# A change to a kernel

A Trainium2 kernel in raw Bass. Each change is traced through the code before it is run; then its result is given, and at the end why.

## The inputs

From the reference program:

~~~python
D_MODEL = 1024
BATCH = 1
SEQ = 512
DEPTH = 2
N_MEM = 256
EPS = 1e-6
POOL_WINDOWS = (2, 4, 8, 16)
POOL_MAX_W = max(POOL_WINDOWS)
POOL_GROUPS = len(POOL_WINDOWS)
POOL_WIDTH = D_MODEL // 2
POOL_GROUP_DIM = POOL_WIDTH // POOL_GROUPS
SGU_WIDTH = D_MODEL // 2
SGU_GROUPS = 4
SGU_GROUP_DIM = SGU_WIDTH // SGU_GROUPS
SGU_CHUNK = 128
EVEN_IN = POOL_WIDTH + 2 * SGU_WIDTH
DIL_HEADS = 8
DIL_HEAD_DIM = 64
DIL_WIDTH = DIL_HEADS * DIL_HEAD_DIM
DIL_PAIRS = ((128, 1), (512, 4), (2048, 16))
DIL_BLOCK = 128
ROPE_THETA = 500000.0
ROPE_DIM = DIL_HEAD_DIM // 4
RET_HEADS = 4
RET_HEAD_DIM = 128
RET_WIDTH = RET_HEADS * RET_HEAD_DIM
RET_CHUNK = 128
RET_THETA = 10000.0
ODD_SIZES = (DIL_WIDTH, DIL_WIDTH, DIL_WIDTH, RET_WIDTH, RET_WIDTH, RET_WIDTH, RET_WIDTH)
ODD_IN = sum(ODD_SIZES)
XATTN_HEADS = 4
XATTN_HEAD_DIM = D_MODEL // XATTN_HEADS
D_FF = -(-8 * D_MODEL // (3 * 256)) * 256
N_EVEN = (DEPTH + 1) // 2
N_ODD = DEPTH // 2
_drawn_inputs = setup_inputs
def setup_inputs(seed: int = 0) -> dict:
    key = jax.random.key(seed)
    ks = iter(jax.random.split(key, 32))
    f32 = jnp.float32
    def normal(shape, fan_in):
        return jax.random.normal(next(ks), shape, f32) * (fan_in ** -0.5)
    def gain(shape):
        return 1.0 + 0.02 * jax.random.normal(next(ks), shape, f32)
    return {
        "x": jax.random.normal(next(ks), (BATCH, SEQ, D_MODEL), f32),
        "mem": jax.random.normal(next(ks), (BATCH, N_MEM, D_MODEL), f32),
        "even_mix_norm": gain((N_EVEN, D_MODEL)),
        "even_w_in": normal((N_EVEN, D_MODEL, EVEN_IN), D_MODEL),
        "pool_w": normal((N_EVEN, POOL_GROUPS, POOL_GROUP_DIM, POOL_GROUP_DIM), POOL_GROUP_DIM),
        "pool_scale": gain((N_EVEN, POOL_WIDTH)),
        "sgu_norm": gain((N_EVEN, SGU_WIDTH)),
        "sgu_w": normal((N_EVEN, SGU_GROUPS, SGU_CHUNK, SGU_CHUNK), SGU_CHUNK),
        "sgu_b": gain((N_EVEN, SGU_GROUPS, SGU_CHUNK)),
        "even_w_out": normal((N_EVEN, POOL_WIDTH + SGU_WIDTH, D_MODEL), POOL_WIDTH + SGU_WIDTH),
        "odd_mix_norm": gain((N_ODD, D_MODEL)),
        "odd_w_in": normal((N_ODD, D_MODEL, ODD_IN), D_MODEL),
        "odd_w_out": normal((N_ODD, DIL_WIDTH + RET_WIDTH, D_MODEL), DIL_WIDTH + RET_WIDTH),
        "xattn_norm": gain((DEPTH, D_MODEL)),
        "mem_norm": gain((DEPTH, D_MODEL)),
        "xattn_wq": normal((DEPTH, D_MODEL, D_MODEL), D_MODEL),
        "xattn_wkv": normal((DEPTH, D_MODEL, 2 * D_MODEL), D_MODEL),
        "xattn_wo": normal((DEPTH, D_MODEL, D_MODEL), D_MODEL),
        "ffn_norm": gain((DEPTH, D_MODEL)),
        "ffn_w_gate_up": normal((DEPTH, D_MODEL, 2 * D_FF), D_MODEL),
        "ffn_w_down": normal((DEPTH, D_FF, D_MODEL), D_FF),
        "final_norm": gain((D_MODEL,)),
    }
def setup_inputs(seed=0):
    import zlib
    import numpy as np
    out = dict(_drawn_inputs(seed))
    spreads = {}
    factors = {'even_mix_norm': 3.057,
     'pool_scale': 4.463,
     'sgu_norm': 8.0,
     'sgu_b': 6.559,
     'odd_mix_norm': 4.555,
     'xattn_norm': 8.0,
     'mem_norm': 8.0,
     'ffn_norm': 3.24,
     'final_norm': 2.754}
    for name, (base, spread) in spreads.items():
        noise = np.random.default_rng([zlib.crc32(name.encode()), seed]).standard_normal(out[name].shape)
        drawn = base * np.exp(spread * noise) if base else spread * noise
        out[name] = __import__('jax').numpy.asarray(drawn.astype(out[name].dtype))
    for name, factor in factors.items():
        out[name] = (out[name] * factor).astype(out[name].dtype)
    return out
~~~

## The kernel

This version passes the check below. Parts that the changes do not touch are left out, as marked.

~~~python
from contextlib import ExitStack
import numpy as np
import concourse.bass as bass
from concourse import mybir
F32 = mybir.dt.float32
F32R = mybir.dt.float32r
ACT = mybir.ActivationFunctionType
ALU = mybir.AluOpType
AX = mybir.AxisListType
P = 128
D = 1024
S = 512
M = 256
KT = D // P
TT = S // P
MT = M // P
DFF = 2816
FT = DFF // P
EPS = 1e-6
LAYERS = 2
RING = 4
LEAD = 3
UW = 1024
WINDOWS = (2, 4, 8, 16)
PAD = 16
DIL_H, RET_H, X_H = 8, 4, 4
DH = 64
# ... lines 28 to 33 stand in the diff
U_X = 2 * KT
F_DN, F_END = 2 * FT, 2 * FT + 3 * KT
KV_UNIT = (0, U_KV + U_MIX0 + U_X + F_END + U_MIX1)
MIX_UNIT = (U_KV, KV_UNIT[1] - U_MIX1)
X_UNIT = (U_KV + U_MIX0, KV_UNIT[1] + U_KV)
F_UNIT = tuple(u + U_X for u in X_UNIT)
UNITS = F_UNIT[1] + F_END
A_V, A_A, A_U, A_POOL, A_SGU, A_OUT0, A_MIX0 = 0, 4, 8, 12, 16, 20, 28
# ... lines 42 to 52 stand in the diff
X_ORDER = (("xs", 0), ("xs", 1), ("xt", 0), ("xs", 2), ("xt", 1), ("xs", 3), ("xt", 2), ("xt", 3))
def aux_plan():
    who, at = [], {}
    def add(name, s):
        at[name] = len(who)
# ... lines 58 to 60 left out
    for layer in range(LAYERS):
# ... lines 62 to 93 left out
def program(nc, d):
    who, aux_at = aux_plan()
    with ExitStack() as ctx:
        def sem(name):
            return ctx.enter_context(nc.semaphore(name))
# ... lines 99 to 109 stand in the diff
        mem_tok = at("mem_tok", 56, [P, MT, D])
        wsum = at("wsum", 8, [P, 3, PAD + S])
# ... lines 112 to 148 left out
        u_hi = at("u_hi", 88, [P, KT, S], F32R)
        u_lo = at("u_lo", 104, [P, KT, S], F32R)
        y_tok = at("y_tok", 88, [P, TT, D])
        hT = fixed("hT", [P, KT, S])
        raw = fixed("raw", [P, RING, UW])
        w_hi = fixed("w_hi", [P, RING, UW], F32R)
# ... lines 155 to 160 stand in the diff
        warm_w = at("warm_w", 126, [P, P])
        sqsum = fixed("sqsum", [P, S])
        rstd_row = fixed("rstd_row", [P, S])
        rstd_mrow = fixed("rstd_mrow", [P, M])
        ident = fixed("ident", [P, P])
        vecs = fixed("vecs", [P, C_ALL])
# ... lines 167 to 175 left out
        rstd_tok = fixed("rstd_tok", [P, TT])
        rstd_m = fixed("rstd_m", [P, MT])
        rstd_v = fixed("rstd_v", [P, TT])
        nmax = fixed("nmax", [P, 2, TT])
# ... lines 180 to 189 stand in the diff
        raw_in = [sem(f"raw_in{i}") for i in range(RING)]
        hi_ready = sem("hi_ready")
        lo_ready = sem("lo_ready")
        unit_used = sem("unit_used")
        acc_done = sem("acc_done")
        acc_drained = sem("acc_drained")
# ... lines 196 to 231 left out
        win_ready = sem("win_ready")
        win_step = sem("win_step")
# ... lines 234 to 239 stand in the diff
        rot_half = sem("rot_half")
        rot_ready = sem("rot_ready")
        dhi_ready = sem("dhi_ready")
        dlo_ready = sem("dlo_ready")
        dve_step = sem("dve_step")
# ... lines 245 to 255 left out
        def lin(c, i, k):
            return c if i is None else i * k + c
        def aux_free(eng, t):
            if t >= 4:
                w = who[t - 4]
# ... lines 261 to 270 stand in the diff
        def kv_split_due(layer, n):
# ... lines 272 to 287 left out
        def freed_v(t):
# ... lines 289 to 294 stand in the diff
        def rows_used(t, tiles, per=1):
            for j in range(tiles):
                for e in range(per):
                    mid[0] += e < per - 1
                    used.append((e == per - 1, t + j + 1 if e == per - 1 else mid[0]))
# ... lines 300 to 313 left out
        for layer in range(LAYERS):
# ... lines 315 to 320 left out
            else:
# ... lines 322 to 324 left out
                for p in range(DIL_H // 2):
                    for _, c in pair_places(p)[0]:
                        used.append((True, a + B_D + c + 1))
                rows_used(a + B_OUT1, KT)
# ... lines 329 to 335 stand in the diff
        block = ctx.enter_context(nc.Block())
        @block.sync
        def _(sp):
            def mem_part(q):
                sp.dma_start(memT[:, 2 * q:2 * q + 2, :], d["mem_t"][:, 2 * q:2 * q + 2, :]).then_inc(mem_in[q + 1], 16)
            def half_unit(j, e):
                c = slice(e * (UW // 2), (e + 1) * (UW // 2))
                sp.dma_start(raw[:, j, c], d["weights"][j, :, c]).then_inc(raw_in[j] if e else first_in[j], 16)
# ... lines 344 to 364 left out
        def _(act):
            def split(n, i=None):
                if n >= UNITS:
                    return
                s = n % RING
                act.wait_ge(raw_in[s], lin(16 * (n // RING + 1), i, 16))
                if n >= RING:
                    slot_free(act, n - RING, i)
                act.activation(w_hi[:, s, :], raw[:, s, :], ACT.Copy).then_inc(hi_ready, 1)
            def residual(norm, j, gcol, t):
                act.wait_ge(acc_drained, t + 1)
                dst = sqsum[:, :] if j == 0 else tmp[:, j % 2, :]
                if j >= 3:
# ... lines 378 to 384 stand in the diff
                act.activation(mem_hi[:, j, :], memT[:, j, :], ACT.Copy,
                               scale=vecs[:, C_MN + 8 * layer + j:C_MN + 8 * layer + j + 1]).then_inc(mhi_ready, 1)
            def kv_hi_parts(layer, n):
                for o in kv_split_due(layer, n):
                    j = kv_tile_of(layer, o)
                    act.wait_ge(acc_drained, KV_ACC[layer] + o + 1)
                    act.activation(kv_tile(j, xk_hi, xv_hi), kv_tile(j, xk, xv), ACT.Copy).then_inc(kvhi_ready, 1)
            def y_hi_part(j, src, scale=1.0):
                act.activation(y_hi[:, j, :], src, ACT.Copy, scale=scale).then_inc(part_hi, 1)
            act.dma_start(vecs[:, :], d["vecs"]).then_inc(vecs_in, 16)
            act.dma_start(raw[:, 0, 0:UW // 2], d["weights"][0, :, 0:UW // 2]).then_inc(first_in[0], 16)
# ... lines 396 to 483 left out
            def cross_attention(layer):
# ... lines 485 to 523 left out
                parts(2)
                parts(3)
# ... lines 526 to 557 stand in the diff
                        split(u0 + F_DN + 3 * j + e + LEAD)
                    if layer == LAYERS - 1 and j == KT - 1:
# ... lines 560 to 564 left out
            def last_squares(e):
                if e == 0:
                    act.wait_ge(sq_added, (KT - 1) * 5 + KT - 3)
                act.wait_ge(acc_drained, F_ACC[1] + A_DN + KT + e)
                act.activation(tmp[:, 1, half(e)], hT[:, KT - 1, half(e)], ACT.Square).then_inc(sq_ready, 1)
            def last_scale(e):
                act.wait_ge(aux_free_v, freed_v(aux_at["last", e]))
# ... lines 572 to 686 left out
        def _(pool):
# ... lines 688 to 712 left out
            for g, win in enumerate(WINDOWS):
# ... lines 714 to 721 left out
                while width < win:
                    last = 2 * width == win
                    if last and g >= 1:
                        pool.wait_ge(d_ready, g)
                    dst = wsum[:, 2 if last else buf, :]
                    lo = 2 * width - 1
# ... lines 728 to 735 left out
                    src, buf, width = dst, 1 - buf, 2 * width
            for layer in range(LAYERS):
                if layer:
                    add_squares(3)
                    norm_power(3)
                    for r in range(16):
                        dst = rot_tile(r)
# ... lines 743 to 756 left out
        def _(dve):
            chain = [0]
            def step(ins):
                chain[0] += 1
                ins.then_inc(dve_step, 1)
                return chain[0]
            def split(n, i=None):
                if n >= UNITS:
                    return
                s = n % RING
                dve.wait_ge(hi_ready, lin(n + 1, i, RING))
                dve.tensor_tensor(w_lo[:, s, :], raw[:, s, :], w_hi[:, s, :].bitcast(F32), ALU.subtract)\
                    .then_inc(lo_ready, 1)
# ... lines 770 to 778 stand in the diff
                if scale is None:
                    ins = dve.tensor_tensor(y_lo[:, j, :], src, y_hi[:, j, :].bitcast(F32), ALU.subtract)
# ... lines 781 to 784 left out
            def mean_to_var(norm):
                t = aux_at["mean", norm]
                dve.wait_ge(aux_done, t + 1)
                n = step(dve.tensor_reduce(ssq[:, :], auxs[t % 4][:, :].rearrange("p (t f) -> p t f", t=TT), AX.X, ALU.add))
                dve.wait_ge(dve_step, n)
                dve.tensor_scalar(var_e[:, :], ssq[:, :], 1.0 / D, EPS, ALU.mult, ALU.add).then_inc(aux_free_v, 1)
            def make_row(norm):
                t = aux_at["row", norm]
                dve.wait_ge(aux_done, t + 1)
                dve.tensor_copy(rstd_row[:, :], auxs[t % 4][:, :]).then_inc(aux_free_v, 1)
                dve.wait_ge(aux_free_v, freed_v(t))
# ... lines 796 to 973 left out
            def cross_attention(layer):
# ... lines 975 to 1047 left out
                parts(3)
                residual_phase(layer, 3 * layer + 2, a0 + A_O, u0 + KT, 1, C_FN + 8 * layer)
# ... lines 1050 to 1090 stand in the diff
                def rotate(r):
                    dst = rot_tile(r)
# ... lines 1093 to 1099 left out
                def dil_lo_part(r):
                    dve.wait_ge(dhi_ready, r + 1)
                    hi, lo = dil_parts(r)
# ... lines 1103 to 1215 left out
                def head_stats(h):
                    t = a0 + B_R + h
                    dve.wait_ge(acc_done, t + 1)
                    for i in range(TT):
                        n = step(dve.bn_stats(stats[:, i, :], acc(t)[:, i * P:(i + 1) * P]))
                    dve.wait_ge(dve_step, n)
                    for i in range(TT):
                        n = step(dve.bn_aggr(mv[:, h, i, :], stats[:, i, :]))
                    dve.wait_ge(dve_step, n)
                    dve.tensor_scalar(rvar[:, h, :], mv[:, h, :, 1], rcol[:, 1, h:h + 1], None, ALU.add).then_inc(rvar_ready, 1)
                def head_shift(h):
                    dve.wait_ge(rrstd_ready, h + 1)
                    dve.scalar_tensor_tensor(out=rshift[:, h, :], in0=mv[:, h, :, 0], scalar=-1.0, in1=rrstd[:, h, :],
                                             op0=ALU.mult, op1=ALU.mult).then_inc(rshift_ready, 1)
# ... lines 1230 to 1236 stand in the diff
                    y_lo_part(4 + h, tmp[:, 2 + h % 2, :], PHM1 + 5 + h, y_ready)
                for h in range(1, RET_H):
# ... lines 1239 to 1262 left out
        def _(pe):
# ... lines 1264 to 1272 left out
            def rows_unit(n, t, x_h, x_l, i=None, before=None, k0=0, kn=KT, last=True):
                out = accs[t % 4][:, 0:x_h.shape[2]]
                s = n % RING
                weights_in(n, i)
                if k0 == 0:
                    acc_free(t, i)
                for k in range(kn):
                    if before is not None:
                        before(k0 + k)
                    w = slice(k * P, (k + 1) * P)
                    ins = three(out, w_hi[:, s, w], w_lo[:, s, w], x_h[:, k0 + k, :], x_l[:, k0 + k, :],
                                k0 + k == 0, last and k == kn - 1)
                ins.then_inc(acc_done if last else unit_used, 1)
# ... lines 1286 to 1329 left out
            def stats_after(norm, first=0, second=1):
                def f(q):
                    if q == first:
                        mean(norm)
                    if q == second:
                        row(norm)
                return f
            def u_in(norm):
                return lambda k: pe.wait_ge(u_ready, 8 * norm + k + 1)
# ... lines 1339 to 1472 left out
            def last_sum(e, first, squares):
                k = aux_at["mean", 6, e]
                for i in range(2):
                    tok = slice((2 * e + i) * P, (2 * e + i + 1) * P)
                    ins = pe.matmul(auxs[k % 4][:, i:i + 1], squares[:, tok], mean_w[:, :], start=first and i == 0,
                                    stop=not first and i == 1)
                return ins
# ... lines 1480 to 1487 left out
            def last_tile():
                for e in range(2):
                    t = F_ACC[1] + A_DN + KT - 1 + e
                    acc_free(t)
                    for q, kn in enumerate((8, 8, 6)):
# ... lines 1493 to 1502 left out
                        if e == 1 and q == 0:
# ... lines 1504 to 1508 left out
                            last_sum(0, False, tmp[:, 1, :]).then_inc(aux_done, 1)
# ... lines 1510 to 1512 left out
                    ins.then_inc(acc_done, 1)
                last_turn(1)
                pe.wait_ge(sq_ready, 8 * 5 + KT + 1)
                last_sum(1, False, tmp[:, 1, :]).then_inc(aux_done, 1)
# ... lines 1517 to 1540 stand in the diff
                a0, u0 = MIX_ACC[1], MIX_UNIT[1]
                cols_units(u0 + U_DV, a0 + B_V, u_hi, u_lo, TT, before=u_in(3), after=stats_after(3))
# ... lines 1543 to 1696 left out
    count = (past & (dist <= 128)).astype(int) + (past & (dist % 4 == 0)) + (past & (dist % 16 == 0))
# ... lines 1698 to 1714 left out
def weight_units(w):
    def rows(a):
        k, m = a.shape[0] // P, a.shape[1] // P
        return a.reshape(k, P, m, P).transpose(2, 1, 0, 3).reshape(m, P, k * P)
# ... lines 1719 to 1723 left out
    def put(u):
        out[n[0]:n[0] + len(u), :, 0:u.shape[2]] = u
        n[0] += len(u)
# ... lines 1727 to 1729 left out
        for part in parts if layer else parts[::-1]:
            put(part)
    for layer in range(LAYERS):
# ... lines 1733 to 1737 left out
        else:
# ... lines 1739 to 1741 left out
            put(rows(odd[:, 1536:2560]))
            put(rows(odd[:, 3072:3584]))
            put(rows(w["odd_w_out"][0]))
# ... lines 1745 to 1752 stand in the diff
                put(down[j:j + 1, :, e * UW:min((e + 1) * UW, DFF)])
    assert n[0] == UNITS
    return out
def kernel(**inputs):
# ... lines 1757 to 1767 left out
    arrays["vecs"] = np.ascontiguousarray(np.concatenate(
        [columns(w[k]) for k in ("even_mix_norm", "odd_mix_norm", "xattn_norm", "ffn_norm", "mem_norm", "pool_scale")],
        axis=1))
# ... lines 1771 to 1782 left out
~~~

## The check

Each version is built for the chip and then run in the instruction-level simulator with its race detector on. The run must end, and the outputs must be finite and agree with the reference within bounds. A version can fail by a data race, a semaphore race, a deadlock, NaN or inf, wrong values, a read of memory that it has not written, or a refusal by the build. The simulator fills memory that was never written with NaN and refuses most reads of bytes that still belong to an earlier tile. The race detector takes semaphore waits and drains, with what follows from them, as order. Queue order serves between TensorE's matmuls and transposes, except in the row-tile case below; on another engine it does not order a compute instruction's write after an earlier compute instruction's read, whatever the distance. It also counts as data races, when nothing orders them, two engines on one PSUM bank and 32-partition quadrant, reads included; two matmuls from different row tiles of one tiling mode into one bank and quadrant; and two Pool instructions in which different Q7 cores both read or both write the same 16 partitions, the cores being counted from each operand's start partition. A wait on an engine's compute instruction covers its earlier compute instructions. Most reads of SBUF or PSUM bytes last written under another tensor's name are refused, padding included.

## Change 1, to the kernel above

~~~diff
--- before.py
+++ after.py
@@ -28,6 +28,8 @@
 NEG = -1e30
 WARM = 10
 HALVED = 3
+PLAIN = 6
+PAIRS = FT - PLAIN
 U_V, U_A, U_OUT0, U_MIX0 = 0, 4, 12, 20
 U_DV, U_DQK, U_RV, U_RQK, U_RG, U_OUT1, U_MIX1 = 0, 4, 12, 16, 24, 28, 36
 U_KV = 2 * KT
@@ -42,11 +44,22 @@
 B_V, B_QK, B_RV, B_D, B_R, B_OUT1, B_MIX1 = 0, 4, 12, 16, 32, 36, 44
 A_K, A_XV, A_KV = 0, 8, 12
 A_Q, A_XO, A_O, A_X = 0, 8, 16, 24
-A_DN, A_F = 2 * FT, 2 * FT + KT
+A_DN, A_F = 2 * PLAIN, 2 * PLAIN + KT
 KV_ACC = (0, A_KV + A_MIX0 + A_X + A_F + B_MIX1)
 MIX_ACC = (A_KV, KV_ACC[1] - B_MIX1)
 X_ACC = (A_KV + A_MIX0, KV_ACC[1] + A_KV)
 F_ACC = tuple(a + A_X for a in X_ACC)
+STEP_B = {1: 0, 7: 1, 6: 2, 2: 3, 4: 4, 5: 5, 3: 6}
+def pair_steps():
+    steps = [(0, 1), (0, 7)]
+    for q in range(PAIRS):
+        if q + 1 < PAIRS:
+            steps += [(q, 6), (q, 2), (q, 4), (q, 5), (q + 1, 1), (q + 1, 7), (q, 3)]
+        else:
+            steps += [(q, 6), (q, 2), (q, 5), (q, 4), (q, 3)]
+    return steps
+STEP_AT = {step: n + 1 for n, step in enumerate(pair_steps())}
+ACT_ORDER = (0, 1, 2, 6, 7, 8, 3, 4, 5, 9, 10)
 C_EVEN, C_ODD, C_XN, C_FN, C_MN, C_PS, C_ALL = 0, 8, 16, 32, 48, 64, 68
 RET_ORDER = (("rs", 1), ("rs", 2), ("rs", 3), ("rv", 0), ("rv", 1), ("rv", 2), ("rv", 3), ("rt", 0), ("rt", 1),
              ("rt", 2), ("rt", 3))
@@ -99,11 +112,21 @@
         def fixed(name, shape, dt=F32):
             return ctx.enter_context(nc.sbuf_tensor(name, shape, dt))
         base = (nc.sbuf_base + 31) // 32 * 32
-        fixed("arena", [P, 130 * 256])
+        fixed("arena", [P, 136 * 256])
         def at(name, kib, shape, dt=F32):
             return nc.alloc_sbuf_tensor_at(name, shape, dt, offset=int(base + kib * 1024))
-        act_hi = at("act_hi", 0, [P, FT, S], F32R)
-        act_lo = at("act_lo", 44, [P, FT, S], F32R)
+        act_f = at("act_f", 0, [P, FT, S])
+        act_lo = at("act_lo", 0, [P, FT, S], F32R)
+        act_hi = at("act_hi", 44, [P, FT, S], F32R)
+        un = at("un", 12, [P, KT, S])
+        uf_hi = at("uf_hi", 32, [P, KT, S], F32R)
+        uf_lo = at("uf_lo", 48, [P, KT, S], F32R)
+        s_f = [at(f"s_f{e}", 68 - 12 * e, [P, 3, S]) for e in range(2)]
+        s_lo = [at(f"s_lo{e}", 68 - 12 * e, [P, 3, S], F32R) for e in range(2)]
+        s_hi = [at(f"s_hi{e}", 74 - 12 * e, [P, 3, S], F32R) for e in range(2)]
+        b_hi = at("b_hi", 80, [P, 7, 4, S // 2], F32R)
+        b_f = at("b_f", 108, [P, 7, 4, S // 2])
+        b_lo = at("b_lo", 108, [P, 7, 4, S // 2], F32R)
         y_hi = at("y_hi", 0, [P, KT, S], F32R)
         y_lo = at("y_lo", 16, [P, KT, S], F32R)
         x_tok = at("x_tok", 0, [P, TT, D])
@@ -155,6 +178,7 @@
         w_lo = fixed("w_lo", [P, RING, UW], F32R)
         memT = fixed("memT", [P, KT, M])
         tmp = fixed("tmp", [P, 4, S])
+        copy_1, copy_u, copy_7 = tmp[:, 2, 0:S // 2], tmp[:, 2, S // 2:S], tmp[:, 3, 0:S // 2]
         junk = tmp[:, 0:2, :].rearrange("p a b -> p (a b)")
         fin_g = memT[:, 0:KT // 2, :].rearrange("p a b -> p (a b)")
         warm = fixed("warm", [P, 1])
@@ -180,10 +204,10 @@
         psums = fixed("psums", [P, 2, TT])
         pinv = fixed("pinv", [P, 2, TT])
         stats = fixed("stats", [P, TT, 6])
-        mv = fixed("mv", [P, RET_H, TT, 2])
-        rvar = fixed("rvar", [P, RET_H, TT])
-        rrstd = fixed("rrstd", [P, RET_H, TT])
-        rshift = fixed("rshift", [P, RET_H, TT])
+        mv = at("mv", 130, [P, RET_H, TT, 2])
+        rvar = at("rvar", 131, [P, RET_H, TT])
+        rrstd = at("rrstd", 132, [P, RET_H, TT])
+        rshift = at("rshift", 133, [P, RET_H, TT])
         rcol = fixed("rcol", [P, 2, RET_H])
         accs = [ctx.enter_context(nc.psum_tensor(f"acc{i}", [P, 512], F32)) for i in range(4)]
         auxs = [ctx.enter_context(nc.psum_tensor(f"aux{i}", [P, 512], F32)) for i in range(4)]
@@ -234,6 +258,20 @@
         d_ready = sem("d_ready")
         silu_ready = sem("silu_ready")
         prod_ready = sem("prod_ready")
+        scaled_ready = sem("scaled_ready")
+        norm_ready = sem("norm_ready")
+        b_ready = sem("b_ready")
+        bhi_ready = sem("bhi_ready")
+        blo_ready = sem("blo_ready")
+        s3_ready = sem("s3_ready")
+        s_ready = sem("s_ready")
+        shi_ready = sem("shi_ready")
+        slo_ready = sem("slo_ready")
+        product_done = sem("product_done")
+        copied = sem("copied")
+        quarter_ready = sem("quarter_ready")
+        gate_ready = sem("gate_ready")
+        up_ready = sem("up_ready")
         ahi_ready = sem("ahi_ready")
         act_ready = sem("act_ready")
         shifted = sem("shifted")
@@ -261,10 +299,10 @@
                 eng.wait_ge(aux_free_v if w == "v" else aux_free_a, who[:t - 3].count(w))
         def slot_free(eng, n, i=None):
             ends, count = used[n]
-            eng.wait_ge(acc_done if ends else unit_used, lin(count, i, RING))
+            eng.wait_ge(product_done if ends is None else acc_done if ends else unit_used, lin(count, i, RING))
         PHX, PHM1 = (8, 24), 16
         XMAX, DMAX = (0, 2 * X_H + TT * DIL_H), 2 * X_H
-        SILU = (0, FT + RET_H)
+        SILU = (0, PLAIN + RET_H)
         ROUND = {0: 1, 1: 3, 2: 4, 3: 5, 4: 6, 5: 7, 6: 8}
         def kv_tile_of(layer, o):
             return o if layer else (KT + o if o < 2 * MT else o - 2 * MT)
@@ -289,6 +327,29 @@
             return who[:t + 1].count("v")
         def freed_a(t):
             return who[:t + 1].count("a")
+        def product_at(layer, q, m):
+            return len(STEP_AT) * layer + STEP_AT[q, m]
+        def copy_at(layer, q, m):
+            return 3 * (PAIRS * layer + q) + {1: 1, 7: 2, 6: 3}[m]
+        def quarter_at(layer, q, c):
+            return 3 * (PAIRS * layer + q) + {11: 1, 21: 2, 22: 3}[c]
+        def third_at(layer, q, n):
+            return 3 * (PAIRS // 2 * layer + q // 2) + n
+        def pair_unit(layer, q):
+            return F_UNIT[layer] + 2 * PLAIN + 2 * q
+        def pair_cols(ring, layer, q):
+            n = pair_unit(layer, q) % RING
+            return ring[:, n:n + 2, :]
+        def region_a(q):
+            return accs[2 * (q % 2)][:, 0:S // 2]
+        def region_c(q):
+            return accs[2 * (q % 2)][:, S // 2:S]
+        def region_e(q):
+            return accs[2 * (q % 2) + 1][:, 0:S // 2]
+        def b_raw(m):
+            if m in (1, 2, 3):
+                return un[:, 0 if m == 1 else 4:4 if m == 1 else 8, half(0 if m < 3 else 1)]
+            return b_f[:, STEP_B[m], :, :]
         def half(e):
             return slice(e * (S // 2), (e + 1) * (S // 2))
         used, mid = [], [0]
@@ -329,7 +390,10 @@
                 kv_used(1)
             rows_used(X_ACC[layer] + A_Q, KT)
             rows_used(X_ACC[layer] + A_O, KT)
-            rows_used(F_ACC[layer], 2 * FT)
+            rows_used(F_ACC[layer], 2 * PLAIN)
+            for q in range(PAIRS):
+                used.append((None, product_at(layer, q, 2)))
+                used.append((None, product_at(layer, q, 4)))
             rows_used(F_ACC[layer] + A_DN, KT, 3)
         assert len(used) == UNITS
         mem_rows = d["mem"].rearrange("a (t p) n -> p (a t) n", p=P)
@@ -378,7 +442,8 @@
                     act.wait_ge(sq_added, (KT - 1) * (norm - 1) + j - 2)
                 act.activation(dst, hT[:, j, :], ACT.Square).then_inc(sq_ready, 1)
                 if gcol is not None:
-                    act.activation(u_hi[:, j, :], hT[:, j, :], ACT.Copy, scale=vecs[:, gcol + j:gcol + j + 1])\
+                    dst = uf_hi if norm in (2, 5) else u_hi
+                    act.activation(dst[:, j, :], hT[:, j, :], ACT.Copy, scale=vecs[:, gcol + j:gcol + j + 1])\
                         .then_inc(uhi_ready, 1)
             def mem_hi_part(layer, j):
                 act.wait_ge(mem_piece(j), 16)
@@ -526,32 +591,108 @@
                 out_phase(layer, 3 * layer + 2, u0 + KT, a0 + A_O, C_FN + 8 * layer)
             def ffn(layer):
                 u0, a0 = F_UNIT[layer], F_ACC[layer]
-                pr0 = layer * FT
+                pr0 = layer * PLAIN
                 if layer == LAYERS - 1:
                     act.dma_start(fin_g, d["final_g"]).then_inc(fin_in, 16)
-                def group(g, i=None):
+                def scaled_input():
+                    act.wait_ge(acc_done, a0)
+                    for k in range(KT):
+                        c = C_FN + 8 * layer + k
+                        ins = act.activation(un[:, k, :], hT[:, k, :], ACT.Copy, scale=vecs[:, c:c + 1])
+                        if k % 4 == 3:
+                            ins.then_inc(scaled_ready, 1)
+                def b_hi_part(m):
+                    if m in (1, 2, 3):
+                        act.wait_ge(norm_ready, 2 * layer + (1 if m == 1 else 2))
+                    else:
+                        act.wait_ge(b_ready, 4 * layer + {7: 1, 5: 2, 6: 3, 4: 4}[m])
+                    act.activation(b_hi[:, STEP_B[m], :, :], b_raw(m), ACT.Copy).then_inc(bhi_ready, 1)
+                def pair_hi(q):
+                    n = pair_unit(layer, q)
+                    act.wait_ge(raw_in[n % RING], 16 * (n // RING + 1))
+                    act.wait_ge(s3_ready, PAIRS * layer + q + 1)
+                    slot_free(act, n - RING)
+                    slot_free(act, n + 1 - RING)
+                    act.activation(pair_cols(w_hi, layer, q), pair_cols(raw, layer, q), ACT.Copy).then_inc(hi_ready, 2)
+                def sum_hi(q):
+                    act.wait_ge(s_ready, PAIRS * layer + q + 1)
+                    act.activation(s_hi[q % 2][:, :, :], s_f[q % 2][:, :, :], ACT.Copy).then_inc(shi_ready, 1)
+                def copy_product(q, m):
+                    act.wait_ge(product_done, product_at(layer, q, m))
+                    if q or layer:
+                        act.wait_ge(quarter_ready, quarter_at(layer, q - 1, {1: 11, 6: 21, 7: 22}[m]))
+                    dst, src = {1: (copy_1, region_a(q)), 6: (copy_u, region_a(q)), 7: (copy_7, region_e(q))}[m]
+                    act.activation(dst, src, ACT.Copy).then_inc(copied, 1)
+                def gate_first(q):
+                    act.wait_ge(quarter_ready, quarter_at(layer, q, 11))
+                    act.activation(tmp[:, 0, half(0)], tmp[:, 0, half(0)], ACT.Silu).then_inc(gate_ready, 1)
+                def gate_tile(q):
+                    act.wait_ge(quarter_ready, quarter_at(layer, q, 22))
+                    act.activation(tmp[:, 1, :], tmp[:, 1, :], ACT.Silu, scale=-1.0).then_inc(gate_ready, 1)
+                def gate_second(q):
+                    act.wait_ge(product_done, product_at(layer, q, 3))
+                    act.activation(tmp[:, 0, half(1)], region_a(q), ACT.Silu).then_inc(gate_ready, 1)
+                def act_hi_part(c):
+                    if c < PLAIN // 2:
+                        act.wait_ge(prod_ready, pr0 + 2 * c + 2)
+                    else:
+                        act.wait_ge(up_ready, third_at(layer, 2 * c - PLAIN, 3))
+                    act.activation(act_hi[:, 2 * c:2 * c + 2, :], act_f[:, 2 * c:2 * c + 2, :], ACT.Copy)\
+                        .then_inc(ahi_ready, 1)
+                for f in range(PLAIN):
+                    n = u0 + 2 * f
                     for e in range(2):
-                        pair = 2 * g + e
-                        n = u0 + 4 * g + 2 * e
-                        if g or e:
-                            act.wait_ge(prod_ready, lin(pr0 + pair, i, 2))
-                        split(n + LEAD, i)
-                        if g or e:
-                            idx = pair - 1 if i is None else i * 2 + (pair - 1)
-                            act.activation(act_hi[:, idx, :], tmp[:, 2 + (pair - 1) % 2, :], ACT.Copy)\
-                                .then_inc(ahi_ready, 1)
-                        if not g and not e:
-                            split(n + 1 + LEAD)
-                        act.wait_ge(acc_drained, lin(a0 + 2 * pair + 1, i, 4))
-                        act.activation(tmp[:, e, :], tmp[:, e, :], ACT.Silu).then_inc(silu_ready, 1)
-                        if g or e:
-                            split(n + 1 + LEAD, i)
-                group(0)
-                group(1)
-                with act.Fori(0, FT // 2 - 2) as i:
-                    group(2, i)
-                act.wait_ge(prod_ready, pr0 + FT)
-                act.activation(act_hi[:, FT - 1, :], tmp[:, 3, :], ACT.Copy).then_inc(ahi_ready, 1)
+                        if n + e + LEAD < u0 + 2 * PLAIN:
+                            split(n + e + LEAD)
+                        if (e == 1) == (f == 0):
+                            act.wait_ge(acc_drained, a0 + 2 * f + 1)
+                            act.activation(tmp[:, f % 2, :], tmp[:, f % 2, :], ACT.Silu).then_inc(silu_ready, 1)
+                    if f == 0:
+                        scaled_input()
+                    if f == 2:
+                        b_hi_part(1)
+                        b_hi_part(7)
+                        b_hi_part(6)
+                        b_hi_part(2)
+                    if f == 3:
+                        b_hi_part(4)
+                        b_hi_part(5)
+                        b_hi_part(3)
+                    if f == PLAIN - 2:
+                        pair_hi(0)
+                        sum_hi(0)
+                copy_product(0, 1)
+                pair_hi(1)
+                copy_product(0, 7)
+                for q in range(PAIRS):
+                    last = q == PAIRS - 1
+                    if q % 2:
+                        gate_second(q - 1)
+                    copy_product(q, 6)
+                    if not last:
+                        sum_hi(q + 1)
+                    if q % 2 == 0:
+                        gate_first(q)
+                        gate_tile(q)
+                    if q in (9, 11, 13):
+                        act_hi_part((q - 9) // 2)
+                    if not last:
+                        copy_product(q + 1, 1)
+                    if q + 2 < PAIRS:
+                        pair_hi(q + 2)
+                    elif not last:
+                        split(u0 + F_DN)
+                        split(u0 + F_DN + 1)
+                    else:
+                        split(u0 + F_DN + 2)
+                        act.wait_ge(product_done, product_at(layer, PAIRS - 2, 3))
+                        for c in (6, 7, 8):
+                            act_hi_part(c)
+                    if not last:
+                        copy_product(q + 1, 7)
+                act.wait_ge(product_done, product_at(layer, PAIRS - 1, 3))
+                for c in (3, 4, 5, 9, 10):
+                    act_hi_part(c)
                 norm = 3 * layer + 3
                 for j in range(KT):
                     for e in range(3):
@@ -770,9 +911,10 @@
             def acc(t):
                 return accs[t % 4]
             def u_lo_part(norm, j, gcol):
+                hi, lo = (uf_hi, uf_lo) if norm in (2, 5) else (u_hi, u_lo)
                 dve.wait_ge(uhi_ready, 8 * norm + j + 1)
-                dve.scalar_tensor_tensor(out=u_lo[:, j, :], in0=hT[:, j, :], scalar=vecs[:, gcol + j:gcol + j + 1],
-                                         in1=u_hi[:, j, :].bitcast(F32), op0=ALU.mult, op1=ALU.subtract)\
+                dve.scalar_tensor_tensor(out=lo[:, j, :], in0=hT[:, j, :], scalar=vecs[:, gcol + j:gcol + j + 1],
+                                         in1=hi[:, j, :].bitcast(F32), op0=ALU.mult, op1=ALU.subtract)\
                     .then_inc(u_ready, 1)
             def y_lo_part(j, src, count, ready, scale=None):
                 dve.wait_ge(part_hi, count)
@@ -1050,41 +1192,165 @@
             def ffn(layer):
                 norm = 3 * layer + 2
                 u0, a0 = F_UNIT[layer], F_ACC[layer]
-                pr0 = layer * FT
-                def lo_of(pair, i=None):
-                    dve.wait_ge(ahi_ready, lin(pr0 + pair + 1, i, 2))
-                    idx = pair if i is None else i * 2 + pair
-                    dve.tensor_tensor(act_lo[:, idx, :], tmp[:, 2 + pair % 2, :], act_hi[:, idx, :].bitcast(F32),
-                                      ALU.subtract).then_inc(act_ready, 1)
-                def group(g, i=None):
-                    for e in range(2):
-                        pair = 2 * g + e
-                        n = u0 + 4 * g + 2 * e
-                        tg = a0 + 4 * g + 2 * e
-                        split(n + LEAD, i)
-                        if pair == 0:
-                            mean_to_var(norm)
-                            split(n + 1 + LEAD)
-                            make_row(norm)
-                        dve.wait_ge(acc_done, lin(tg + 1, i, 4))
-                        dve.tensor_tensor(tmp[:, e, :], acc(tg)[:, :], rstd_row[:, :], ALU.mult)\
-                            .then_inc(acc_drained, 1)
-                        if pair >= 1:
-                            lo_of(pair - 1, i)
-                        if pair:
-                            split(n + 1 + LEAD, i)
-                        dve.wait_ge(acc_done, lin(tg + 2, i, 4))
-                        dve.tensor_tensor(tmp[:, 2 + e, :], acc(tg + 1)[:, :], rstd_row[:, :], ALU.mult)\
-                            .then_inc(acc_drained, 1)
-                        dve.wait_ge(silu_ready, lin(SILU[layer] + pair + 1, i, 2))
-                        dve.wait_ge(acc_drained, lin(tg + 2, i, 4))
-                        dve.tensor_tensor(tmp[:, 2 + e, :], tmp[:, 2 + e, :], tmp[:, e, :], ALU.mult)\
-                            .then_inc(prod_ready, 1)
-                group(0)
-                group(1)
-                with dve.Fori(0, FT // 2 - 2) as i:
-                    group(2, i)
-                lo_of(FT - 1)
+                pr0 = layer * PLAIN
+                def normalised(e):
+                    dve.wait_ge(scaled_ready, 2 * layer + e + 1)
+                    tiles = un[:, 4 * e:4 * e + 4, :]
+                    dve.tensor_tensor(tiles, tiles, rstd_row[:, :].rearrange("p (a s) -> p a s", a=1).broadcast_to([P, 4, S]),
+                                      ALU.mult).then_inc(norm_ready, 1)
+                b11, b12 = un[:, 0:4, half(0)], un[:, 0:4, half(1)]
+                b21, b22 = un[:, 4:8, half(0)], un[:, 4:8, half(1)]
+                def b_sum(m):
+                    if m == 7:
+                        dve.wait_ge(norm_ready, 2 * layer + 2)
+                        ins = dve.tensor_tensor(b_raw(7), b22, b12, ALU.subtract)
+                    elif m == 5:
+                        ins = dve.tensor_tensor(b_raw(5), b11, b12, ALU.subtract)
+                    elif m == 6:
+                        dve.wait_ge(b_ready, 4 * layer + 2)
+                        ins = dve.scalar_tensor_tensor(out=b_raw(6), in0=b_raw(5), scalar=-1.0, in1=b22, op0=ALU.mult,
+                                                       op1=ALU.subtract)
+                    else:
+                        dve.wait_ge(b_ready, 4 * layer + 3)
+                        ins = dve.scalar_tensor_tensor(out=b_raw(4), in0=b_raw(6), scalar=-1.0, in1=b21, op0=ALU.mult,
+                                                       op1=ALU.subtract)
+                    ins.then_inc(b_ready, 1)
+                def b_lo_part(m):
+                    dve.wait_ge(bhi_ready, 7 * layer + STEP_B[m] + 1)
+                    dve.tensor_tensor(b_lo[:, STEP_B[m], :, :], b_raw(m), b_hi[:, STEP_B[m], :, :].bitcast(F32),
+                                      ALU.subtract).then_inc(blo_ready, 1)
+                def first_sums(q):
+                    n, sums = pair_unit(layer, q), s_f[q % 2]
+                    x, y = n % RING, (n + 1) % RING
+                    dve.wait_ge(raw_in[x], 16 * (n // RING + 1))
+                    dve.wait_ge(raw_in[y], 16 * (n // RING + 1))
+                    if q >= 2:
+                        dve.wait_ge(product_done, product_at(layer, q - 2, 5))
+                    i = step(dve.tensor_tensor(sums[:, 0, :], raw[:, y, 0:512], raw[:, y, 512:1024], ALU.add))
+                    dve.tensor_tensor(raw[:, y, 512:1024], raw[:, x, 0:512], raw[:, y, 512:1024], ALU.add)\
+                        .then_inc(s3_ready, 1)
+                    dve.wait_ge(dve_step, i)
+                    return step(dve.tensor_tensor(sums[:, 1, :], sums[:, 0, :], raw[:, x, 0:512], ALU.add))
+                def last_sum(q, i):
+                    n, sums = pair_unit(layer, q), s_f[q % 2]
+                    if q >= 2:
+                        dve.wait_ge(product_done, product_at(layer, q - 2, 3))
+                    dve.wait_ge(dve_step, i)
+                    dve.tensor_tensor(sums[:, 2, :], sums[:, 1, :], raw[:, n % RING, 512:1024], ALU.add).then_inc(s_ready, 1)
+                def pair_lo(q):
+                    dve.wait_ge(hi_ready, pair_unit(layer, q) + 2)
+                    dve.tensor_tensor(pair_cols(w_lo, layer, q), pair_cols(raw, layer, q),
+                                      pair_cols(w_hi, layer, q).bitcast(F32), ALU.subtract).then_inc(lo_ready, 2)
+                def sum_lo(q):
+                    dve.wait_ge(shi_ready, PAIRS * layer + q + 1)
+                    dve.tensor_tensor(s_lo[q % 2][:, :, :], s_f[q % 2][:, :, :], s_hi[q % 2][:, :, :].bitcast(F32),
+                                      ALU.subtract).then_inc(slo_ready, 1)
+                def quarter(q, c):
+                    f = PLAIN + 2 * (q // 2) + c // 20
+                    dst = (act_f[:, f, :] if q % 2 else tmp[:, c // 20, :])[:, half(1 if c == 22 else 0)]
+                    m, of = {11: (2, 1), 21: (4, 6), 22: (5, 7)}[c]
+                    dve.wait_ge(product_done, product_at(layer, q, m))
+                    dve.wait_ge(copied, copy_at(layer, q, of))
+                    if c == 21:
+                        dve.wait_ge(product_done, product_at(layer, q, 7))
+                    part, copy = {11: (region_c(q), copy_1), 21: (region_e(q), copy_u), 22: (region_a(q), copy_7)}[c]
+                    dve.tensor_tensor(dst, part, copy, ALU.add).then_inc(quarter_ready, 1)
+                def up_first(q):
+                    f = PLAIN + q - 1
+                    dve.wait_ge(gate_ready, third_at(layer, q, 1))
+                    dve.wait_ge(quarter_ready, quarter_at(layer, q, 11))
+                    dve.tensor_tensor(act_f[:, f, half(0)], act_f[:, f, half(0)], tmp[:, 0, half(0)], ALU.mult)\
+                        .then_inc(up_ready, 1)
+                def up_tile(q):
+                    f = PLAIN + q
+                    dve.wait_ge(gate_ready, third_at(layer, q, 2))
+                    dve.wait_ge(quarter_ready, quarter_at(layer, q, 22))
+                    dve.scalar_tensor_tensor(out=act_f[:, f, :], in0=act_f[:, f, :], scalar=-1.0, in1=tmp[:, 1, :],
+                                             op0=ALU.mult, op1=ALU.mult).then_inc(up_ready, 1)
+                def up_second(q):
+                    f = PLAIN + q - 1
+                    dve.wait_ge(gate_ready, third_at(layer, q, 3))
+                    dve.wait_ge(product_done, product_at(layer, q, 3))
+                    dve.tensor_tensor(act_f[:, f, half(1)], region_a(q), tmp[:, 0, half(1)], ALU.mult).then_inc(up_ready, 1)
+                def act_lo_part(c):
+                    dve.wait_ge(ahi_ready, FT // 2 * layer + ACT_ORDER.index(c) + 1)
+                    dve.tensor_tensor(act_lo[:, 2 * c:2 * c + 2, :], act_f[:, 2 * c:2 * c + 2, :],
+                                      act_hi[:, 2 * c:2 * c + 2, :].bitcast(F32), ALU.subtract).then_inc(act_ready, 1)
+                for f in range(PLAIN):
+                    n, t = u0 + 2 * f, a0 + 2 * f
+                    if n + LEAD < u0 + 2 * PLAIN:
+                        split(n + LEAD)
+                    if f == 0:
+                        mean_to_var(norm)
+                        split(n + 1 + LEAD)
+                        make_row(norm)
+                    dve.wait_ge(acc_done, t + 1)
+                    dve.tensor_tensor(tmp[:, f % 2, :], acc(t)[:, :], rstd_row[:, :], ALU.mult).then_inc(acc_drained, 1)
+                    if f and n + 1 + LEAD < u0 + 2 * PLAIN:
+                        split(n + 1 + LEAD)
+                    if f == 1:
+                        normalised(0)
+                    if f == 2:
+                        b_sum(7)
+                        b_sum(5)
+                    if f == 3:
+                        b_lo_part(1)
+                        b_lo_part(7)
+                    if f == 4:
+                        b_lo_part(4)
+                        b_lo_part(5)
+                        b_lo_part(3)
+                    if f == PLAIN - 1:
+                        pair_lo(0)
+                        sum_lo(0)
+                    dve.wait_ge(acc_done, t + 2)
+                    dve.tensor_tensor(tmp[:, 2 + f % 2, :], acc(t + 1)[:, :], rstd_row[:, :], ALU.mult)\
+                        .then_inc(acc_drained, 1)
+                    dve.wait_ge(silu_ready, SILU[layer] + f + 1)
+                    dve.wait_ge(acc_drained, t + 2)
+                    dve.tensor_tensor(act_f[:, f, :], tmp[:, 2 + f % 2, :], tmp[:, f % 2, :], ALU.mult)\
+                        .then_inc(prod_ready, 1)
+                    if f == 1:
+                        normalised(1)
+                    if f == 2:
+                        b_sum(6)
+                        b_sum(4)
+                    if f == 3:
+                        b_lo_part(6)
+                        b_lo_part(2)
+                    if f == PLAIN - 2:
+                        i = first_sums(0)
+                        last_sum(0, i)
+                i = first_sums(1)
+                for q in range(PAIRS):
+                    last = q == PAIRS - 1
+                    if q and q % 2 == 0:
+                        up_second(q - 1)
+                    if last:
+                        split(u0 + F_DN)
+                        split(u0 + F_DN + 1)
+                    else:
+                        last_sum(q + 1, i)
+                        pair_lo(q + 1)
+                    quarter(q, 11)
+                    quarter(q, 21)
+                    if not last:
+                        sum_lo(q + 1)
+                    quarter(q, 22)
+                    if q + 2 < PAIRS:
+                        i = first_sums(q + 2)
+                    if q % 2:
+                        up_first(q)
+                        up_tile(q)
+                    if q in (10, 12, 14):
+                        act_lo_part((q - 10) // 2)
+                    if last:
+                        split(u0 + F_DN + 2)
+                        for c in (6, 7, 8):
+                            act_lo_part(c)
+                up_second(PAIRS - 1)
+                for c in (3, 4, 5, 9, 10):
+                    act_lo_part(c)
                 residual_phase(layer, 3 * layer + 3, a0 + A_DN, u0 + F_DN, 3, C_ODD if layer == 0 else None)
             def odd_mixer():
                 a0, u0 = MIX_ACC[1], MIX_UNIT[1]
@@ -1230,7 +1496,7 @@
                 def gated(h):
                     t = aux_at["rt", h]
                     dve.wait_ge(aux_done, t + 1)
-                    dve.wait_ge(silu_ready, FT + h + 1)
+                    dve.wait_ge(silu_ready, PLAIN + h + 1)
                     dve.tensor_tensor(tmp[:, 2 + h % 2, :], auxs[t % 4][:, :], gate[:, h, :], ALU.mult)\
                         .then_inc(aux_free_v, 1)
                 def ret_lo_part(h):
@@ -1517,24 +1783,59 @@
             def ffn(layer):
                 norm = 3 * layer + 2
                 u0, a0 = F_UNIT[layer], F_ACC[layer]
-                def group(g, i=None):
-                    for e in range(4):
-                        rows_unit(u0 + 4 * g + e, a0 + 4 * g + e, u_hi, u_lo, i,
-                                  before=u_in(norm) if g == 0 and e == 0 else None)
-                        if g == 0:
-                            stats_after(norm)(e)
-                group(0)
-                group(1)
-                with pe.Fori(0, FT // 2 - 2) as i:
-                    group(2, i)
+                def product(q, m):
+                    half_unit, sums = {1: 0, 2: 1, 4: 2, 7: 3}, {5: 0, 6: 1, 3: 2}
+                    if m in half_unit:
+                        n, c = pair_unit(layer, q) + half_unit[m] // 2, half_unit[m] % 2 * 512
+                        hi, lo = [w[:, n % RING, c:c + 512] for w in (w_hi, w_lo)]
+                    else:
+                        hi, lo = [w[q % 2][:, sums[m], :] for w in (s_hi, s_lo)]
+                    out = region_c(q) if m == 2 else region_e(q) if m in (4, 7) else region_a(q)
+                    if q == 0:
+                        pe.wait_ge(blo_ready, 7 * layer + STEP_B[m] + 1)
+                    if m == 1:
+                        pe.wait_ge(lo_ready, pair_unit(layer, q) + 2)
+                    if m in (1, 7):
+                        if q < 2:
+                            pe.wait_ge(acc_drained, a0 + 2 * PLAIN - 3 + 2 * q + m // 7)
+                        else:
+                            pe.wait_ge(quarter_ready, quarter_at(layer, q - 2, 22))
+                    if m == 1 and q >= 2:
+                        pe.wait_ge(up_ready if q % 2 else gate_ready, third_at(layer, q - 2, 3))
+                    if m == 6:
+                        pe.wait_ge(slo_ready, PAIRS * layer + q + 1)
+                        pe.wait_ge(copied, copy_at(layer, q, 1))
+                    if m == 4:
+                        pe.wait_ge(copied, copy_at(layer, q, 7))
+                    if m == 5:
+                        pe.wait_ge(copied, copy_at(layer, q, 6))
+                    if m == 3:
+                        pe.wait_ge(quarter_ready, quarter_at(layer, q, 22))
+                    for k in range(4):
+                        w = slice(k * P, (k + 1) * P)
+                        x_h, x_l = b_hi[:, STEP_B[m], k, :], b_lo[:, STEP_B[m], k, :]
+                        pe.matmul(out, hi[:, w], x_h, start=(k == 0 and m in (1, 7)), stop=False, skip_group_check=True)
+                        pe.matmul(out, hi[:, w], x_l, start=False, stop=False, skip_group_check=True)
+                        ins = pe.matmul(out, lo[:, w], x_h, start=False, stop=(k == 3), skip_group_check=True)
+                    ins.then_inc(product_done, 1)
+                for n in range(2 * PLAIN):
+                    rows_unit(u0 + n, a0 + n, uf_hi, uf_lo, before=u_in(norm) if n == 0 else None)
+                    stats_after(norm)(n)
+                for q, m in pair_steps():
+                    product(q, m)
                 for j in range(KT):
+                    if j in (0, 2):
+                        q = PAIRS - 2 + j // 2
+                        pe.wait_ge(quarter_ready, quarter_at(layer, q, 22))
+                        pe.wait_ge(up_ready if j else gate_ready, third_at(layer, q, 3))
                     if layer == LAYERS - 1 and j == KT - 1:
                         last_tile()
                         return
                     for e, kn in enumerate((8, 8, 6)):
                         rows_unit(u0 + F_DN + 3 * j + e, a0 + A_DN + j, act_hi, act_lo, k0=8 * e, kn=kn,
                                   last=(e == 2),
-                                  before=(lambda k: pe.wait_ge(act_ready, FT * layer + k + 1)) if j == 0 else None)
+                                  before=(lambda k: pe.wait_ge(act_ready, FT // 2 * layer + ACT_ORDER.index(k // 2) + 1))
+                                  if j == 0 else None)
                     if layer == LAYERS - 1 and j:
                         turn_out(j - 1)
             def odd_mixer():
@@ -1745,8 +2046,12 @@
             put_kv(1)
         put(rows(w["xattn_wq"][layer]))
         put(rows(w["xattn_wo"][layer]))
-        gu = rows(w["ffn_w_gate_up"][layer])
-        put(gu.reshape(2, FT, P, UW).transpose(1, 0, 2, 3).reshape(2 * FT, P, UW))
+        gu = rows(w["ffn_w_gate_up"][layer]).reshape(2, FT, P, UW).transpose(1, 0, 2, 3)
+        put(gu[0:PLAIN].reshape(2 * PLAIN, P, UW))
+        for f in range(PLAIN, FT, 2):
+            for e in range(2):
+                put(gu[f, e][None])
+                put(np.concatenate([gu[f + 1, e][:, 512:1024], gu[f + 1, e][:, 0:512]], axis=1)[None])
         down = rows(w["ffn_w_down"][layer])
         for j in range(KT):
             for e in range(3):
~~~

### Trace

1. Hunks in order.
 - Constants: `PLAIN = 6`, `PAIRS = 16`; accumulator offsets shift (`A_DN = 12`).
 - Step tables `STEP_B`, `pair_steps`, `STEP_AT`, `ACT_ORDER`.
 - Arena 130 to 136 KiB; new overlays `act_f`, `un`, `uf_*`, `s_*`, `b_*`; `mv`, `rvar`, `rrstd`, `rshift` move to 130..133 KiB.
 - `tmp` rows 2 and 3 are named `copy_1`, `copy_u`, `copy_7`.
 - Fourteen new semaphores; `slot_free` gains `product_done`; index helpers and PSUM regions inside `accs`.
 - `used`: two entries per pair.
 - ACT: `uf_hi` target, new `ffn`. DVE: `uf_lo`, new `ffn`, SILU count. PE: new `ffn` with seven products per pair.
 - Host: second tile of each pair stored with its K halves swapped.

2. Is the algebra right? For one pair, x = [A11|A12] and y = [A22|A21]. `first_sums` makes S1 = A22+A21, then A11+A21 in place of A21, then S2 = S1+A11; `last_sum` makes S2+A12. The inputs are b7 = b22-b12, b5 = b11-b12, b6 = b12-b11-b22 and b4 = b11-b12+b22-b21. p1+p2 gives C11 and p1+p6+p5+p3 gives C12. p1+p6+p7+p4 gives -C21 and p1+p6+p7+p5 gives -C22. The negated row is met by `scale=-1.0` in `gate_tile` and `scalar=-1.0` in `up_tile`. The values close.

3. Do the written-bits serve? `start=(k == 0 and m in (1, 7))`. Product 1 starts bank `2*(q%2)` and clears its bits; product 2 writes columns 256:512 of that bank with clear bits and overwrites. Products 6, 5, 3 add in columns 0:256. Product 7 starts the other bank and 4 adds to it. This closes.

4. Counts. `STEP_AT` for q=0: (0,1)=1, (0,7)=2, (0,6)=3, (0,2)=4, (0,4)=5, (0,5)=6, (1,1)=7, (1,7)=8, (0,3)=9. The last pair runs 6, 2, 5, 4, 3. In total 16*7 = 112, and layer 1 adds 112. Copies run 1, 7, 6 per pair on ACT, matching `copy_at`; quarters run 11, 21, 22, matching `quarter_at`.

5. Slot reuse: the x unit is freed by product 2 and the y unit by product 4. Product 7, which reads the second half of y, comes before both. Product 1 comes before 2. For the last pair 4 comes after 5, still counted through `STEP_AT`. This closes.

6. Overlays. `act_f` tile 6 starts at 12 KiB, over `un`. Its first write is `quarter(1, 11)`, after product (1,2); PE has waited by then for `blo_ready` of all seven steps of q=0, so the reads of `un` are over. `act_hi` parts 6..8 occupy 68..80 KiB, over `s_*0`, last used by q=14; ACT waits for product (14,3). Parts 3..5 occupy 56..68 and parts 9 and 10 80..88, after product (15,3). Those close.

7. Space. The arena grows 6144 bytes and 320 bytes of data leave the fixed set. The printed fixed tensors add about 86 KiB to 136 KiB, near 222 KiB. The remaining small tensors and the base are partly left out, so the total cannot be formed; the earlier version already stood near 216 KiB with the same ones. A refusal stays possible but is not shown.

8. PSUM banks now. `accs` are `[P, 512] F32`, 2 KiB per partition, one bank each. `region_a(q)` is `accs[2 * (q % 2)][:, 0:S // 2]` and `region_c(q)` is `accs[2 * (q % 2)][:, S // 2:S]`: the same bank, all four quadrants.

9. Product 1 to product 6: ACT's `copy_product(q, 1)` reads `region_a`, and PE waits `copied, copy_at(layer, q, 1)` before 6. Product 7 goes to the odd bank, and 4 waits for the copy of 7. These are ordered.

10. Product 6 to product 2: can PE write the bank while ACT reads it? At q=0, product 6 raises `product_done` to 3. ACT's `copy_product(0, 6)` waits `product_done >= 3` and reads `region_a(0)`, bank acc0. PE goes straight to product (0,2). Its waits in `product` are only `blo_ready` for q=0; no branch names m == 2. It writes `region_c(0)`, acc0 again. The wait for `copied, copy_at(layer, q, 6)` stands under `m == 5`, two products later. So nothing puts the read before product 2.

11. Could something place that ACT read after product 2 instead? Before `copy_product(q, 6)` ACT waits `product_done` for (q,6), and for odd q the `gate_second(q-1)` wait on (q-1,3), which is earlier. `quarter_ready` for (q-1,21) is earlier too. At q=0 layer 0 the preceding ACT instructions are `copy_product(0, 1)`, `pair_hi(1)` and `copy_product(0, 7)`. `pair_hi(1)` needs `s3_ready` and `slot_free` on units 4 and 3 before the pair, which are plain units. None needs product (0,2). A middle trip, q=7: product (7,6), then (7,2) with no wait at all; the same pair on acc2 is unordered. The last trip, q=15, starts 6, 2 as well and repeats it.

12. A second place. DVE's `quarter(q, 11)` waits product 2 and the copy of 1, then reads `region_c`. ACT may still be reading `region_a` of that bank for copy 6: two readers on different engines with no order between them. PE's product 5 writes `region_a` after the copy of 6 but with no wait for quarter 11, so a DVE read and a PE write also meet in one bank. Only product 3 waits for `quarter_ready` (q,22).

13. Does disjointness of columns excuse it? The Trainium skill's PSUM page says a collision is counted per bank and quadrant, with disjoint columns and read against read included. The check states the same. Both accesses span all 128 partitions, so all quadrants are shared.

14. Other banks: `gate_second` and `up_second` read `region_a` after product 3; product (q+2,1) waits for the third of `gate_ready` or `up_ready` and for quarter 22, so those close. The down projection waits likewise at j = 0 and 2.

15. Ranking. The algebra, counts and overlays hold. The unordered pair of step 10 is met in the first pair of layer 0 on every schedule: the ACT copy of `region_a` against PE's product 2 in the same bank. Step 12 adds two more of the same kind. No earlier wait cycle or unwritten read was found. The forecast is a data race on a PSUM bank.

Verdict before the run: it fails with a data race (chance of passing: 10 in 100).

### Result

The version failed with a data race.

~~~text
PsumBankConflict: PSUM bank conflict (core 0): Activation READ(acc0) and the earlier PE WRITE(acc0) both use PSUM bank 0, partitions 0-31, and nothing orders them: the earlier instruction is PE instruction #1716 and engine Activation is only synchronized with PE instructions through #1704.
Prior Instruction I-7051 :  PE Matmult out=[dt.float32@acc0_set+256:[[512, 128], [1, 256]]] in=[dt.float32r@b_hi_61_set+3840:[[7168, 128], [1, 256]], dt.float32r@w_lo_set+896:[[4096, 128], [1, 128]]] start_tensor_calc=False stop_tensor_calc=True tile_size=(128, 128) tile_position=(0, 0)  update:S[product_done]++1
Current Instruction I-702 : ACT Activation wait:S[product_done]>=3 out=[dt.float32@tmp_set+1280:[[2048, 128], [1, 256]]] in=[dt.float32@acc0_set:[[512, 128], [1, 256]], 0, 1, 0] func=ActivationFunctionType.Copy  update:S[copied]++1
~~~

## Trying a fix

Steps 10 and 12 found it: #1704 ends product 6, #1716 product 2, both on `acc0`. Product 2 needs copy 6's wait, product 5 quarter 11's. By the queue-order rule, `first_sums` and even-pair quarters also overwrite what DVE read earlier; `dve_step` and `up_ready` order those.

~~~diff
--- before.py
+++ after.py
@@ -1228,7 +1228,7 @@
                         dve.wait_ge(product_done, product_at(layer, q - 2, 5))
                     i = step(dve.tensor_tensor(sums[:, 0, :], raw[:, y, 0:512], raw[:, y, 512:1024], ALU.add))
+                    dve.wait_ge(dve_step, i)
                     dve.tensor_tensor(raw[:, y, 512:1024], raw[:, x, 0:512], raw[:, y, 512:1024], ALU.add)\
                         .then_inc(s3_ready, 1)
-                    dve.wait_ge(dve_step, i)
                     return step(dve.tensor_tensor(sums[:, 1, :], sums[:, 0, :], raw[:, x, 0:512], ALU.add))
                 def last_sum(q, i):
@@ -1252,4 +1252,6 @@
                     dve.wait_ge(product_done, product_at(layer, q, m))
                     dve.wait_ge(copied, copy_at(layer, q, of))
+                    if c == 11 and q and q % 2 == 0:
+                        dve.wait_ge(up_ready, third_at(layer, q - 1, 2))
                     if c == 21:
                         dve.wait_ge(product_done, product_at(layer, q, 7))
@@ -1808,6 +1810,8 @@
                     if m == 4:
                         pe.wait_ge(copied, copy_at(layer, q, 7))
+                    if m == 2:
+                        pe.wait_ge(copied, copy_at(layer, q, 6))
                     if m == 5:
-                        pe.wait_ge(copied, copy_at(layer, q, 6))
+                        pe.wait_ge(quarter_ready, quarter_at(layer, q, 11))
                     if m == 3:
                         pe.wait_ge(quarter_ready, quarter_at(layer, q, 22))
~~~

Product 2 now follows copy 6, so quarter 11 does too, and product 5 follows quarter 11: every access to that bank is chained. Copy 6 needs only product 6 and earlier quarters, and quarter 11 needs only product 2, so no cycle appears, in the last pair either. The DVE waits name earlier instructions. Counts and space stay unchanged. The main risk is a hidden fault in left-out overlays or in layer 1. Chance of passing: 70 in 100.

The patched version passed the check.

The run bears out the patch as a whole in the check, and its PE wait before product 2 orders the accesses that the message names; the patched version was not run on a chip. The two PE waits give up the overlap of product 2 with copy 6 and of product 5 with quarter 11.

Neither the PE hunk nor the two DVE hunks were tested alone. The sentence "quarter 11 needs only product 2" under the patch is false: `quarter` also waits for `copied`, and now, in even pairs after the first, for `up_ready`.

## Why change 1 failed

The rule that decides the case is the check's: two engines may not meet on one PSUM bank and quadrant without an order, reads included. The Trainium skill's PSUM page agrees: a bank and quadrant collide even at disjoint columns. Before the change each tile of the gate and up products had a whole bank, and the call of `acc_free` in `rows_unit`, whose body is left out, by its name and place held the next writer back until that bank was drained.

On a chip. There a matmul racing a read raises an error and can return wrong data, so on a chip the result could be wrong where the two overlap; this kernel was not run on one.

The trace in hindsight. The forecast was right. Step 10 decided it, with the pair the message names. Steps 8, 9 and 11 recount correctly. Step 12's two further conflicts follow from the code and were not run on their own; the waits of the patched version order both.

Step 15's "The algebra, counts and overlays hold" skipped the reuse of `tmp`, which no step tested. For even q after the first, quarters 11 and 21 write `tmp` rows that `up_first(q-1)` and `up_tile(q-1)` read on DVE, and no printed wait of the failing version orders them. The patched version waits for `up_ready` before quarter 11, which covers quarters 21 and 22 behind it, so likely a second race was there; no run showed it.

Step 2 names the sum written "in place of A21" but no step asked what orders that write. In `first_sums` the first instruction reads `raw[:, y, 512:1024]` and the next one overwrites it, with no wait between them in the failing version. The moved `dve_step` wait orders these two instructions.

Step 7's doubt is settled: the version built. Step 7 rested partly on left-out lines.

To carry over. When partial results of different products share a PSUM bank by columns, check for each read on another engine that the next matmul into any column of that bank, in a quadrant that the read touches, is ordered after it, and that reads of it by two engines are ordered too. Under this check, also look for a wait covering the earlier read wherever an engine other than TensorE overwrites bytes that it read itself.
